# A change to a kernel

A Trainium2 kernel in raw Bass. Each change is traced through the code before it is run; then its result is given, and at the end why.

## The inputs

From the reference program:

~~~python
D_MODEL = 1024
BATCH = 1
SEQ = 1024
DEPTH = 1
HEAD_DIM = 64
BLOCK_Q = 128
NORM_EPS = 1e-6
NEG_INF = -1e30
ATTN_SCALE = HEAD_DIM ** -0.5
SWA_HEADS = 4
SWA_KV_HEADS = 2
SWA_GROUP = SWA_HEADS // SWA_KV_HEADS
SWA_WINDOW = 128
FOX_HEADS = 4
SB_HEADS = 4
DSA_HEADS = 4
IDX_HEADS = 4
IDX_DIM = 64
IDX_SCALE = IDX_DIM ** -0.5
DSA_TOPK_MAX = 256
T5_BUCKETS = 32
T5_MAX_DISTANCE = 128
T5_HEADS = SWA_HEADS + DSA_HEADS
N_BRANCHES = 4
BRANCH_WIDTH = 4 * HEAD_DIM
N_GROUPS = 4
EXPERTS_PER_GROUP = 8
N_EXPERTS = N_GROUPS * EXPERTS_PER_GROUP
EXPERT_FF = 512
TOP_K_IN_GROUP = 2
MOE_BLOCK = 128
IN_COLS = sum(IN_SPLITS)
kernel_name = 'hybrid_gated_swa_fox_stickbreak_dsa_hmoe'
_drawn_inputs = setup_inputs
def setup_inputs(seed: int = 0) -> dict:
    key = jax.random.key(seed)
    ks = jax.random.split(key, 17)
    f32 = jnp.float32
    nrm = lambda k, shp: jax.random.normal(k, shp, f32)
    return {
        'x': nrm(ks[0], (BATCH, SEQ, D_MODEL)),
        'norm_mix_g': 1.0 + 0.02 * nrm(ks[1], (DEPTH, D_MODEL)),
        'w_in': nrm(ks[2], (DEPTH, D_MODEL, IN_COLS)) * D_MODEL ** -0.5,
        'forget_bias': jax.random.uniform(ks[3], (DEPTH, FOX_HEADS), f32, 1.0, 5.0),
        'attn_sinks': 0.5 * nrm(ks[4], (DEPTH, SWA_HEADS)),
        'qk_gain': 1.0 + 0.02 * nrm(ks[5], (DEPTH, 3, 2, HEAD_DIM)),
        'w_branch': nrm(ks[6], (DEPTH, N_BRANCHES, BRANCH_WIDTH, D_MODEL)) * BRANCH_WIDTH ** -0.5,
        'w_out': nrm(ks[7], (DEPTH, D_MODEL, D_MODEL)) * D_MODEL ** -0.5,
        't5_table': 0.5 * nrm(ks[8], (T5_BUCKETS, T5_HEADS)),
        'norm_ffn_g': 1.0 + 0.02 * nrm(ks[9], (DEPTH, D_MODEL)),
        'w_router_group': nrm(ks[10], (DEPTH, D_MODEL, N_GROUPS)) * D_MODEL ** -0.5,
        'b_router_group': 0.01 * nrm(ks[11], (DEPTH, N_GROUPS)),
        'w_router_expert': nrm(ks[12], (DEPTH, D_MODEL, N_EXPERTS)) * D_MODEL ** -0.5,
        'b_router_expert': 0.01 * nrm(ks[13], (DEPTH, N_EXPERTS)),
        'w_expert_up': nrm(ks[14], (DEPTH, N_EXPERTS, D_MODEL, 2 * EXPERT_FF)) * D_MODEL ** -0.5,
        'w_expert_down': nrm(ks[15], (DEPTH, N_EXPERTS, EXPERT_FF, D_MODEL)) * EXPERT_FF ** -0.5,
    }
def setup_inputs(seed=0):
    import zlib
    import numpy as np
    out = dict(_drawn_inputs(seed))
    spreads = {}
    factors = {'attn_sinks': 200.0, 'qk_gain': 4.021, 'b_router_group': 10.437, 'b_router_expert': 3.004}
    for name, (base, spread) in spreads.items():
        noise = np.random.default_rng([zlib.crc32(name.encode()), seed]).standard_normal(out[name].shape)
        drawn = base * np.exp(spread * noise) if base else spread * noise
        out[name] = jnp.asarray(drawn.astype(out[name].dtype))
    for name, factor in factors.items():
        out[name] = (out[name] * factor).astype(out[name].dtype)
    return out
~~~

## The kernel

This version passes the check below. Parts that the changes do not touch are left out, as marked.

~~~python
from contextlib import ExitStack, contextmanager
import numpy as np
import concourse.bass as bass
from concourse import mybir
ALU = mybir.AluOpType
ACT = mybir.ActivationFunctionType
AX = mybir.AxisListType.X
F32 = mybir.dt.float32
FR = mybir.dt.float32r
BF16 = mybir.dt.bfloat16
I32 = mybir.dt.int32
U32 = mybir.dt.uint32
P = 128
D = 1024
T = 1024
KC = D // P
NT = T // P
HALF = 512
HD = 64
# ... lines 20 to 37 left out
GROUPS, PER_GROUP, EXPERTS, FF = 4, 8, 32, 512
MAX_BLOCKS = 48
SLOTS = (MAX_BLOCKS + 4) * P
PAIR, RING, RAW = 2, 4, 12
UP_PAIRS, DOWN_PAIRS = KC // PAIR, FF // P // PAIR
PAIRS = UP_PAIRS + DOWN_PAIRS
FOUND = 5
# ... lines 45 to 49 left out
    def sem(name):
        made.append(nc.alloc_semaphore(name))
        return made[-1]
# ... lines 53 to 78 left out
def build(nc, a, out):
# ... lines 80 to 89 left out
    with ExitStack() as top:
        ident = top.enter_context(nc.sbuf_tensor("ident", [P, P], F32))
        lg = top.enter_context(nc.sbuf_tensor("lg", [P, NT, 36], F32))
        sem = top.enter_context(semaphores(nc))
        ring = WeightRing(nc, sem, next_address(nc))
        landed = [[sem(f"{name}_stored{s}") for s in range(2)] for name in ("x2", "h2")]
        g_stored = [sem(f"gates_stored{s}") for s in range(2)]
        with ExitStack() as joint:
            with ExitStack() as mem:
# ... lines 99 to 112 left out
                mix(nc, a, sem, block, logged, ident, lg, slots_qk, selm, sel_at, oh_at, oh, ol, qkh, qkl, vtok, crow,
                    gatesT, out, h2d, landed, ring, g_stored, last_gate, stream.fg_at)
            ring.add_parts(nc, top)
            eblk = top.enter_context(nc.sbuf_tensor("eblk", [1, MAX_BLOCKS + 2], I32))
            pairs = top.enter_context(nc.sbuf_tensor("pairs", [1, 1], I32))
            route_and_experts(nc, a, sem, block, logged, ident, lg, eblk, pairs, slots, h2d, out, ring, landed)
# ... lines 119 to 134 left out
GATE_PIECE = V_PIECES + QK_CHUNKS
# ... lines 136 to 139 left out
def project(nc, a, ident, hT, stream, selm, sel_at, qkh, qkl, vtok):
# ... lines 141 to 144 left out
    with ExitStack() as c:
        sb = lambda n, s, d=F32: c.enter_context(nc.sbuf_tensor(n, s, d))
        sem = c.enter_context(semaphores(nc))
        raw, wh, wl = stream.raw, stream.wh, stream.wl
        w_loaded, w_high, w_low = stream.w_loaded, stream.w_high, stream.w_low
        xt = [sb(f"pj_x{s}", [P, D]) for s in range(3)]
# ... lines 151 to 176 left out
        r = xt[0:2]
# ... lines 178 to 233 left out
        def _(sp):
            def load_x(t):
                if t >= 3:
                    sp.wait_ge(x_turned, t - 2)
                sp.dma_start(xt[t % 3][:, :], x[t]).then_inc(x_loaded[t % 3], 16)
# ... lines 239 to 262 left out
            sp.dma_start(g[:, :], a["norm_mix_g"].to_broadcast([P, D])).then_inc(g_loaded, 16)
# ... lines 264 to 301 left out
        def _(pool):
# ... lines 303 to 316 left out
            def low(p):
                pool.wait_ge(w_high, p + 1)
                hi, lo, src = parts_of(p)
                pool.tensor_tensor(lo, src, hi.bitcast(F32), ALU.subtract).then_inc(w_low, 1)
            for p in range(pieces):
                low(p)
        @block.scalar
        def _(act):
            act.preload_act_table_set("natural_log_exp_and_others")
            def root(t):
                act.wait_ge(x_loaded[t % 3], 16 * (t // 3 + 1))
                act.activation(ob[:, :], xt[t % 3][:, :], ACT.Square, accum_out=ss[:, t:t + 1]).then_inc(x_act, 1)
# ... lines 329 to 424 left out
        def _(dve):
            dve.wait_ge(g_loaded, 16)
            def scale_x(t):
                dve.wait_ge(x_act, 3 * t + 3)
                dve.scalar_tensor_tensor(xt[t % 3][:, :], xt[t % 3][:, :], rs[:, t:t + 1], g[:, :], ALU.mult,
                                         ALU.mult).then_inc(x_scaled, 1)
            def h_lo(t):
                dve.wait_ge(h_high, t + 1)
                hi, lo = (n[:, :, t * P:(t + 1) * P] for n in hT)
                dve.tensor_tensor(lo, pt[t % 2][:, :, :], hi.bitcast(F32), ALU.subtract).then_inc(h_low, 1)
# ... lines 435 to 445 left out
            def square_low(k, h):
                dve.wait_ge(sq_high, place_in_normed(k) * 2 + h + 1)
                dve.tensor_tensor(sq_lo[h][:, :], sq[h][:, :], sq_hi[h][:, :].bitcast(F32), ALU.subtract).then_inc(sq_low, 1)
# ... lines 449 to 466 left out
            def out_low(k):
                dve.wait_ge(o_high, k + 1)
                dve.tensor_tensor(ol[:, :], ob[:, :], oh[:, :].bitcast(F32), ALU.subtract).then_inc(o_low, 1)
# ... lines 470 to 525 left out
        def _(pe):
            pe.wait_ge(consts, 6)
            def turn_x(t):
# ... lines 529 to 531 left out
                for k in range(KC):
                    last = pe.transpose(pt[t % 2][:, k, :], xt[t % 3][:, k * P:(k + 1) * P], ident[:, :])
# ... lines 534 to 639 left out
def select_and_gate(nc, a, sem, block, hT, stream, slots, selm, sel_at, qkh, qkl, gatesT, crow, t5line, g_stored):
    with ExitStack() as c:
# ... lines 642 to 681 left out
        place = lambda k: (GATE_PIECE + k) % 3
# ... lines 683 to 701 left out
        def _(sp):
            def load(k):
                sp.wait_ge(w_low, GATE_PIECE + k - 2)
                sp.dma_start(raw[place(k)][:, :], a["w_gate"][k]).then_inc(w_loaded[place(k)], 16)
# ... lines 706 to 712 left out
            sp.dma_start(slots.far[:, :], a["t5_table"][last:last + 1, NH:2 * NH].to_broadcast([P, NH])).then_inc(bias_loaded, 16)
            sp.dma_start(slots.sink[:, :], a["attn_sinks"][0:1, 0:NH].to_broadcast([P, NH])).then_inc(bias_loaded, 16)
# ... lines 715 to 725 left out
        def _(pool):
# ... lines 727 to 733 left out
            def low(k):
                pool.wait_ge(w_high, GATE_PIECE + k + 1)
                w2 = wh[side(k)][:, :, :].rearrange("p k n -> p (k n)")
                pool.tensor_tensor(wl[side(k)][:, :, :].rearrange("p k n -> p (k n)"), raw[place(k)][:, :],
                                   w2.bitcast(F32), ALU.subtract).then_inc(w_low, 1)
            low(2)
            low(3)
            pool.wait_ge(lines_out, 2)
            pool.dma_start(t5line.rearrange("v h n -> h v n"), lines[:, :, :]).then_inc(lines_stored, 16)
            low(4)
# ... lines 744 to 748 left out
            low(5)
            low(6)
# ... lines 751 to 757 left out
            low(7)
            low(8)
# ... lines 760 to 762 left out
            low(9)
            low(10)
# ... lines 765 to 767 left out
            low(11)
# ... lines 769 to 772 left out
            for k in range(12, NG):
                low(k)
            pool.wait_ge(c_stored, 16 * C_STORES)
        @block.scalar
        def _(act):
# ... lines 778 to 783 left out
            def high(k):
                act.wait_ge(w_loaded[place(k)], raw_count(k))
                act.wait_ge(gated, k * 2 - 2)
                act.activation(wh[side(k)][:, :, :], raw[place(k)][:, :].rearrange("p (k n) -> p k n", k=KC),
# ... lines 788 to 795 left out
        def _(dve):
# ... lines 797 to 806 left out
            dve.tensor_tensor(fb[:, :], fb[:, :], fa[:, :], ALU.subtract).then_inc(f_dve, 1)
# ... lines 808 to 812 left out
            dve.tensor_tensor(fhl[:, 1, :], fg[:, :], f32(fhl[:, 0, :]), ALU.subtract).then_inc(f_dve, 1)
# ... lines 814 to 818 left out
            for number, pair in enumerate(PICK_PAIRS):
# ... lines 820 to 843 left out
                if number == 1:
# ... lines 845 to 850 left out
                    for h in range(NH):
                        half = slice(h % 2 * BAND, (h % 2 + 1) * BAND)
                        dve.tensor_scalar(slots.t5[:, NH + h, :], tp[2 + h // 2][:, half], slots.far[:, h:h + 1], None,
                                          ALU.subtract).then_inc(tiles_made, 1)
# ... lines 855 to 883 left out
        self.sem, self.n = sem, 0
# ... lines 885 to 889 left out
KINDS = ("sb", "dsa", "swa", "fox")
# ... lines 891 to 924 left out
        both = c.enter_context(nc.sbuf_tensor(f"at_qk{numbers[0]}", [P, 2, 4, T], FR, side="right"))
# ... lines 926 to 955 left out
def mix(nc, a, sem, block, logged, ident, lg, slots, selm, sel_at, oh_at, oh, ol, qkh, qkl, vtok, crow, gatesT, out, h2d, landed, ring, gates_stored, last_gate, weights_end):
# ... lines 957 to 975 left out
    ORDER = [branch[kind] for kind in KINDS]
    NB = len(ORDER)
# ... lines 978 to 980 left out
    with ExitStack() as c:
# ... lines 982 to 1026 left out
        class Split:
            def __init__(self, name, high_at, low_at):
                self.raw = over(f"{name}_raw", [P, T], low_at)
                self.high = over(f"{name}_high", [P, T], high_at, FR)
                self.low = over(f"{name}_low", [P, T], low_at, FR)
        wb = [Split("mg_wb0", keep_at, keep_at + ROW), Split("mg_wb1", slots.t5_at, slots.t5_at + ROW)]
        slot_2 = slots.shared_at[1]
        wo = [Split(f"or_wo{k}", at, at + ROW) for k, at in enumerate((t_at, slot_2, slot_2 + 2 * ROW, x_at, pT_at, v_at))]
        wo += wb
        o_raw = over("mg_o_raw", [P, KC, T], oh_at + KC * ROW)
        second_pair = o_raw[:, 2 * branch["fox"], :].rearrange("p (i n) -> p i n", i=NT)
# ... lines 1038 to 1046 stand in the diff
        g = in_oh("or_g", 10)
        assert ring.raw_at[IN_ROUTE[1]] + 2 * ROW <= oh_at
        assert oh_at + 11 * ROW <= ring.raw_at[IN_ROUTE[2]] and ring.raw_at[IN_ROUTE[3]] + 2 * ROW <= oh_at + 2 * KC * ROW
        yp = [t_all[:, :, :, :].rearrange("p s b n -> p (s b n)"), o_all[:, :, :].rearrange("p s n -> p (s n)")]
        tp = s_ps[0]
        lp = [s_ps[1][:, s * HALF:s * HALF + P] for s in range(2)]
        v_loaded = {kind: sem(f"at_v_loaded_{kind}") for kind in KINDS}
        logits = sem("at_logits")
        soft = sem("at_soft_sb")
        scanned = sem("at_scanned_sb")
# ... lines 1057 to 1121 left out
        def o_parts(g):
            pair, half, _ = groups[g][2]
            H = 2 * pair
# ... lines 1125 to 1128 left out
        def _(sp):
            def load_v(kind):
                first, last = v_head(kind, 0) * (HD + 1), (v_head(kind, NH - 1) + 1) * (HD + 1)
                place, h = v_place[kind]
                at = h * (HD + 1)
                sp.dma_start(place[:, :, at:at + last - first], vtok[:, first:last].rearrange("(b p) d -> p b d", p=P)).then_inc(v_loaded[kind], 16)
            def load_wb(k):
                sp.dma_start(wb[k % 2].raw[:, :], a["w_br"][k]).then_inc(wb_loaded[k % 2], 16)
            def load_gate(n):
                k, j = divmod(n, NB)
                sp.dma_start(gt[n % 4], gatesT[k * 4 + ORDER[j]]).then_inc(g_loaded[n % 4], 16)
            def load_wo(k):
                sp.dma_start(wo[k].raw[:, :], a["w_out"][:, k, :]).then_inc(wo_loaded[k], 16)
            def load_x(tile):
                sp.dma_start(xt[tile % 2][:, :], x_in[tile]).then_inc(x_loaded[tile % 2], 16)
# ... lines 1144 to 1186 left out
            sp.dma_start(br[:, :], a["b_router"].to_broadcast([P, 36])).then_inc(small_loaded, 16)
# ... lines 1188 to 1190 left out
            sp.dma_start(g[:, :], a["norm_ffn_g"].to_broadcast([P, D])).then_inc(small_loaded, 16)
            for tile in range(NT):
# ... lines 1193 to 1196 left out
                sp.dma_start(tiles(out)[tile], x2[s][:, :]).then_inc(x2_stored[s], 16)
                if tile == LAST:
                    for j in range(UP_PAIRS, PAIRS):
                        load_pair(sp, a, ring, PAIRS + j, 0, j)
                sp.wait_ge(h2_made, tile + 1)
                sp.dma_start(tiles(h2d)[tile], h2[s][:, :]).then_inc(h2_stored[s], 16)
                if 1 <= tile <= len(IN_ROUTE):
                    load_pair(sp, a, ring, IN_ROUTE[tile - 1], 0, tile - 1)
        @block.gpsimd
        def _(pool):
# ... lines 1207 to 1215 left out
            for n in o_group.values():
                after_group(pool, copied, n)
                hi, lo, raw = o_parts(n)
                pool.tensor_tensor(lo, raw, hi.bitcast(F32), ALU.subtract).then_inc(o_low, 1)
# ... lines 1220 to 1223 left out
        def _(act):
# ... lines 1225 to 1230 left out
            def weigh(u):
                kind, W = kind_of(u), len(keys(u)) * P
                done = weighed
                nm = negmax[u % 4][:, 0:1]
                after(act, shaped, u)
                if kind == "dsa":
                    act.activation(x[u % 2][:, 0:W], x[u % 2][:, 0:W], ACT.Exp, bias=nm, scale=-1.0).then_inc(done, 1)
                    return
                after_keys(act, turned, u - 2)
                if kind == "fox":
                    act.activation(x[u % 2][:, 0:W], s_ps[u % 2][:, 0:W], ACT.Exp, bias=nm).then_inc(done, 1)
                else:
                    act.activation(t[u % 2][:, BAND - W:BAND + 1], x[u % 2][:, BAND - W:BAND + 1], ACT.Exp, bias=nm,
                                   scale=-1.0, accum_out=den[u % 4][:, :]).then_inc(done, 1)
# ... lines 1245 to 1249 left out
            def copy_turned(g, u):
                _, b, n = groups[g]
                done = copied
                after_group(act, turned, g)
                if b is None:
                    hi, _, raw = o_parts(g)
                    act.activation(hi, flat(t_ps[g % 2]), ACT.Copy)
                    act.activation(raw, flat(t_ps[g % 2]), ACT.Copy).then_inc(done, 1)
# ... lines 1258 to 1260 left out
                act.activation(pT[u % 2][:, b:b + n, :], t_ps[g % 2][:, 0:n, :], ACT.Copy).then_inc(done, 1)
# ... lines 1262 to 1304 left out
            def square(tile, cols, total, made_):
                act.wait_ge(x2_made, made_)
                act.activation(junk[:, cols], x2[tile % 2][:, cols], ACT.Square, accum_out=total).then_inc(squared, 1)
# ... lines 1308 to 1330 left out
        def _(dve):
# ... lines 1332 to 1334 left out
            def shape(u):
# ... lines 1336 to 1338 left out
                S, X = s_ps[u % 2], x[u % 2]
                peak = negmax[u % 4][:, :]
                done = shaped
                if kind == "fox":
                    after(dve, logits, u)
                    dve.tensor_reduce(peak, S[:, 0:W], AX, ALU.max, negate=True).then_inc(done, 1)
                    return
                if kind == "sb":
# ... lines 1347 to 1356 left out
                    dve.tensor_tensor(X[:, 0:W], keep[u % 2][:, T - W + 1:T + 1], keep[u % 2][:, T - W:T],
                                      ALU.subtract).then_inc(done, 1)
                    return
                after_keys(dve, turned, u - 2)
                if kind == "swa":
# ... lines 1362 to 1364 left out
                    bias_and_peak(X[:, BAND - W:BAND], S[:, 0:W], slots.t5[:, h, BAND - W:], slots.sink_neg[:, h:h + 1],
                                  peak).then_inc(done, 1)
# ... lines 1367 to 1369 left out
                if i < 2:
                    bias_and_peak(X[:, 0:W], S[:, 0:W], T5[:, BAND - W:], -PICKED, peak).then_inc(done, 1)
# ... lines 1372 to 1377 left out
                bias_and_peak(X[:, n0:W], X[:, n0:W], sel[:, n0:W], part[u % 2][:, 0:1], peak).then_inc(done, 1)
            def finish(u):
# ... lines 1380 to 1383 left out
                place = o[:, i, H % 2 * HD:(H % 2 + 1) * HD]
                done = finished
# ... lines 1386 to 1389 left out
                chain.did(dve.reciprocal(rden[u % 2][:, :], total))
                chain.wait(dve)
                dve.tensor_scalar(place, O[:, 0:HD], rden[u % 2][:, 0:1], None, ALU.mult).then_inc(done, 1)
            def low_part(pair):
                return dve.tensor_tensor(pair.low[:, :], pair.raw[:, :], pair.high[:, :].bitcast(F32), ALU.subtract)
# ... lines 1395 to 1401 left out
            def parts(tile, k0=0, k1=KC):
# ... lines 1403 to 1410 left out
                dve.tensor_tensor(ml[s][:, k0:k1, :], here, mh[s][:, k0:k1, :].bitcast(F32), ALU.subtract).then_inc(m_low, 1)
# ... lines 1412 to 1453 left out
            dve.tensor_tensor(wr[:, :, :], wr[:, :, :], gcol[:, :].unsqueeze(2).to_broadcast([P, KC, P]), ALU.mult).then_inc(scaled, 1)
            def add_x(tile, cols, n):
# ... lines 1456 to 1463 left out
                dve.tensor_tensor(x2[s][:, cols], yp[s][:, cols], xt[s][:, cols], ALU.add).then_inc(x2_made, 1)
            def norm(tile):
# ... lines 1466 to 1470 left out
                dve.scalar_tensor_tensor(h2[s][:, :], x2[s][:, :], rs[:, tile:tile + 1], g[:, :], ALU.mult, ALU.mult).then_inc(h2_made, 1)
# ... lines 1472 to 1490 left out
        def _(pe):
# ... lines 1492 to 1564 left out
            def branch_product(n):
                k, j = divmod(n, NB)
                b = ORDER[j]
# ... lines 1568 to 1575 left out
                weights = [(wb[k % 2].high[:, at:at + P], wb[k % 2].low[:, at:at + P]) for at in (2 * b * P, (2 * b + 1) * P)]
# ... lines 1577 to 1586 left out
            def partial(tile, k, h, first, final):
# ... lines 1588 to 1591 left out
                pe.matmul(bank, mh[s][:, k, :], wo[k].low[:, cols], start=False, stop=False)
                return pe.matmul(bank, ml[s][:, k, :], wo[k].high[:, cols], start=False, stop=final)
            def turn_x2(tile, k0, k1, n):
# ... lines 1595 to 1597 left out
                for k in range(k0, k1):
                    last = pe.transpose(tp[:, k * P:(k + 1) * P], x2[tile % 2][:, k * P:(k + 1) * P], ident[:, :])
# ... lines 1600 to 1637 left out
                    last = partial(LAST, k, h, k == 0, k == KC - 1)
                    if k == KC - 1:
                        last.then_inc(projected, 1)
                    if h == 0 and k == 3:
                        turn_x2(LAST - 1, 0, KC, LAST)
                    if h == 1 and k == 1:
                        route(LAST - 1, 0, KC, LAST)
                    if h == 1 and k == 5:
                        turn_x2(LAST, 0, KC // 2, NT)
            turn_x2(LAST, KC // 2, KC, NT + 1)
# ... lines 1648 to 1654 stand in the diff
        self.raw = [nc.alloc_sbuf_tensor_at(f"ex_raw{g}", [P, PAIR, D], F32, offset=self.raw_at[g]) for g in range(RAW)]
        self.base, self.end = base, base + RAW * size
        self.w_loaded = [sem(f"ex_w_loaded{g}") for g in range(RAW)]
        self.w_high = sem("ex_w_high")
        self.w_low = sem("ex_w_low")
        self.used = sem("ex_used")
    def add_parts(self, nc, c):
        sb = lambda n, s, d=F32: c.enter_context(nc.sbuf_tensor(n, s, d))
        assert next_address(nc) == self.base
        sb("ex_raw_place", [P, (self.end - self.base) // 4])
# ... lines 1665 to 1668 left out
def load_pair(sp, a, ring, slot, e, j):
    view = a["w_expert"]
    src = view[e] if isinstance(e, int) else view[bass.ds(e, 1)].rearrange("a j p f -> (a j) p f")
    sp.dma_start(ring.raw[slot][:, :, :].rearrange("p k f -> p (k f)"), src[j]).then_inc(ring.w_loaded[slot], 16)
def split_high(act, ring, slot, r):
    act.activation(ring.wh[r][:, :, :], ring.raw[slot][:, :, :], ACT.Copy).then_inc(ring.w_high, 1)
def split_low(dve, ring, slot, r):
    dve.tensor_tensor(ring.wl[r][:, :, :], ring.raw[slot][:, :, :], ring.wh[r][:, :, :].bitcast(F32),
                      ALU.subtract).then_inc(ring.w_low, 1)
def route_and_experts(nc, a, sem, block, logged, ident, lg, eblk, pairs, slots, h2d, out, ring, landed):
    with ExitStack() as c:
# ... lines 1680 to 1683 left out
        gs = sb("rt_gs", [P, NT, GROUPS])
# ... lines 1685 to 1689 left out
        gsum = sb("rt_gsum", [P, NT, 1])
        pg = sb("rt_pg", [P, NT, 1])
        ein = sb("rt_ein", E8)
        esc = sb("rt_esc", E8)
        eoh = [sb(f"rt_eoh{k}", E8) for k in range(2)]
        ratio = sb("rt_ratio", [P, NT, 1])
        rsum = sb("rt_rsum", [P, NT, 1])
        rinv = sb("rt_rinv", [P, NT, 1])
        full = sb("rt_full", [P, 2, NT, EXPERTS], BF16)
        ones = sb("rt_ones", [P, P], BF16)
        before = sb("rt_before", [P, P], BF16)
# ... lines 1701 to 1706 left out
        near = sb("rt_near", [P, NT, FOUND], BF16)
        near_pos = esc[:, :, 0:FOUND]
        gate_near, gate_rest = ein[:, 0:2, :], ein[:, 2:4, :]
        found = sb("rt_found", [P, FOUND], I32)
        gate_part = sb("rt_gate_part", [P, 2, NT, 3], BF16)
        gate_found = sb("rt_gate_found", [P, 2])
        pos = sb("rt_pos", [P, 2, NT], I32)
        entry = sb("rt_entry", [P, 2, NT, 2], I32)
# ... lines 1715 to 1728 left out
        wh, wl = ring.wh, ring.wl
        w_loaded, w_high, w_low, used = ring.w_loaded, ring.w_high, ring.w_low, ring.used
# ... lines 1731 to 1747 left out
        ids_ps = c.enter_context(nc.psum_tensor("rt_ids", [P, FOUND + 3, 2], F32))
# ... lines 1749 to 1755 left out
        near_ranks = gp[:, 0:NT * FOUND].rearrange("p (t b) -> p t b", t=NT)
        gates_at = ids_ps[:, FOUND:, :].rearrange("p a n -> p (a n)").rearrange("p (b n) -> p b n", b=2)
        cmp = xa[1][:, 512:768].rearrange("p (e t) -> p e t", e=EXPERTS)
        ranks = yp[:, 0:NT * EXPERTS].rearrange("p (t e) -> p t e", t=NT)
        sums = yp[:, HALF:HALF + NT * EXPERTS].rearrange("p (t e) -> p t e", t=NT)
        row = ap_[0:1, 0, :]
        consts = sem("rt_consts")
        zeroed = sem("rt_zeroed")
        d = sem("rt_d")
        e_done = sem("rt_e_done")
        summed_up = sem("rt_summed_up")
        ranked = sem("rt_ranked")
        near_ranked = sem("rt_near_ranked")
        ids_summed = sem("rt_ids_summed")
# ... lines 1770 to 1775 stand in the diff
        planned = sem("rt_planned")
        emptied = sem("rt_emptied")
        placed = sem("rt_placed")
        cleared = sem("ex_cleared")
        ids_x_loaded = [sem(f"ex_ids_x_loaded{s}") for s in range(2)]
        ids_o_loaded = [sem(f"ex_ids_o_loaded{s}") for s in range(2)]
        gathered = [sem(f"ex_gathered{s}") for s in range(2)]
        scattered = [sem(f"ex_scattered{s}") for s in range(2)]
        wait_carrier = sem("ex_wait_carrier")
        x_turned = sem("ex_x_turned")
# ... lines 1786 to 1797 left out
        last_made = sem("ex_last_made")
        sv = slots.rearrange("(b p) a -> b p a", p=P)
        trips = lambda eng: eng.value_load(pairs[0:1, 0:1], min_val=EXPERTS // 2 - 1, max_val=MAX_BLOCKS // 2 - 1)
        position = lambda b, j: (b + 1) * PAIRS + j
        place = lambda s, j: ((s + 1) % 2 * PAIRS + j) % RAW
        SKIPPED = UP_PAIRS
        LAST_SLOT = place(1, PAIRS - 1)
        LAST_RING = LAST_SLOT % RING
        CONSTS = 16
        marks = {}
# ... lines 1808 to 1820 stand in the diff
            def step(b, s):
                e = expert(b + 1)
                for j in range(PAIRS):
                    if j == UP_PAIRS:
                        e = expert(b)
                    sp.wait_ge(w_low, position(b, j) - RAW + 1)
                    load_pair(sp, a, ring, place(s, j), e, j)
            with sp.Fori(0, n) as it:
                step(it * 2 + 1, 1)
                step(it * 2 + 2, 0)
            e = expert(n * 2 + 1)
            for j in range(UP_PAIRS, PAIRS):
                sp.wait_ge(w_low, position(n * 2 + 1, j) - RAW + 1)
                load_pair(sp, a, ring, place(1, j), e, j)
            for s in range(2):
                sp.wait_ge(gathered[s], n * 16 + 32)
# ... lines 1837 to 1840 left out
                sp.wait_ge(scattered[s], n * 16 + 16)
                sp.sem_inc(wait_carrier, 1)
        @block.vector
        def _(dve):
            dve.wait_ge(logged, NT)
            dve.sem_inc(scaled, 1)
            dve.sem_inc(ring.w_low, FIRST)
            done = [0]
            def step(ins):
                done[0] += 1
# ... lines 1851 to 1857 stand in the diff
            e = lg[:, :, GROUPS:GROUPS + EXPERTS].rearrange("p t (q j) -> p t q j", q=GROUPS)
            def first_max(oh, scores, top, rank, work, k):
                step(dve.tensor_tensor(work, scores, bc(top, [P, NT, k]), ALU.is_equal))
                step(dve.tensor_tensor(work, work, rank.unsqueeze(1).to_broadcast([P, NT, k]), ALU.mult))
                step(dve.tensor_reduce(peak[:, :, :], work, AX, ALU.max))
                step(dve.tensor_tensor(oh, work, bc(peak[:, :, :], [P, NT, k]), ALU.is_equal))
            def spread(k):
                step(dve.tensor_tensor(full[:, k, :, :].rearrange("p t (q j) -> p t q j", q=GROUPS),
                                       eoh[k][:, :, :].unsqueeze(2).to_broadcast(QJ),
                                       goh[:, :, :].unsqueeze(3).to_broadcast(QJ), ALU.mult))
            dve.wait_ge(consts, 2)
            step(dve.tensor_reduce(m0[:, :, :], g, AX, ALU.max))
            step(dve.tensor_tensor(gs[:, :, :], g, bc(m0[:, :, :], G4), ALU.subtract))
            marks["group"] = done[0]
            first_max(goh[:, :, :], g, m0[:, :, :], rank4[:, :], esc[:, :, 0:GROUPS], GROUPS)
            step(dve.tensor_tensor(by_group, e, goh[:, :, :].unsqueeze(3).to_broadcast(QJ), ALU.mult))
            step(dve.tensor_reduce(ein[:, :, :].unsqueeze(3), by_group.rearrange("p t q j -> p t j q"), AX, ALU.add))
            step(dve.tensor_reduce(m1[:, :, :], ein[:, :, :], AX, ALU.max))
            first_max(eoh[0][:, :, :], ein[:, :, :], m1[:, :, :], rank8[:, :], esc[:, :, :], PER_GROUP)
            step(dve.scalar_tensor_tensor(ein[:, :, :], eoh[0][:, :, :], PICKED, ein[:, :, :], ALU.mult, ALU.add))
            step(dve.tensor_reduce(m2[:, :, :], ein[:, :, :], AX, ALU.max))
            first_max(eoh[1][:, :, :], ein[:, :, :], m2[:, :, :], rank8[:, :], esc[:, :, :], PER_GROUP)
            step(dve.tensor_tensor(near_pos[:, :, :], eoh[0][:, :, 0:FOUND], eoh[1][:, :, 0:FOUND], ALU.add))
            step(dve.tensor_tensor(near[:, :, :], near_pos[:, :, :], goh[:, :, 0:1].to_broadcast([P, NT, FOUND]), ALU.mult))
            marks["near"] = done[0]
            for k in range(2):
                spread(k)
            marks["full"] = done[0]
            step(dve.tensor_tensor(ratio[:, :, :], m2[:, :, :], m1[:, :, :], ALU.subtract))
            marks["ratio"] = done[0]
            def find(b):
                step(dve.tensor_tensor(at_spot[b], spot[:, :].unsqueeze(1).to_broadcast([P, NT, P]),
                                       near_pos[:, :, b:b + 1].to_broadcast([P, NT, P]), ALU.is_equal))
                marks["at_spot", b] = done[0]
            def number_tokens(b):
                dve.wait_ge(ids_summed, b + 1)
                dve.tensor_scalar(found[:, b:b + 1], ids_at[b][:, 0:1], ids_at[b][:, 1:2], float(T), ALU.add,
                                  ALU.add).then_inc(ids_ready, 1)
            def low_in_route(p):
                dve.wait_ge(ring.w_high, p + 1)
                split_low(dve, ring, p, p % RING)
            def low(b, s, j, skipped=0):
                dve.wait_ge(w_high, position(b, j) + 1 - skipped)
                split_low(dve, ring, place(s, j), place(s, j) % RING)
            def x_lo(b, s):
                dve.wait_ge(x_high, b + 1)
                dve.tensor_tensor(xl[s][:, :, :], xp[:, :, :], xh[s][:, :, :].bitcast(F32), ALU.subtract).then_inc(x_low, 1)
            def gate_up(b, last_up):
                dve.wait_ge(silu_done, b + 1)
                dve.wait_ge(used, last_up)
                dve.tensor_tensor(act_[:, :], upp[:, :], gl[:, :], ALU.mult).then_inc(act_made, 1)
            def a_lo(b, high=ah, low=al):
                dve.wait_ge(a_high, b + 1)
                dve.tensor_tensor(low[:, 0:FC, :], ap_[:, :, :], high[:, 0:FC, :].bitcast(F32), ALU.subtract).then_inc(a_low, 1)
            def rows_low():
                for part in range(2):
                    rows = slice(part * KC // 2, (part + 1) * KC // 2)
                    dve.wait_ge(first_high, part + 1)
                    dve.tensor_tensor(xl[0][:, rows, :], xp[:, rows, :], xh[0][:, rows, :].bitcast(F32),
                                      ALU.subtract).then_inc(first_low, 1)
# ... lines 1918 to 1925 left out
            marks["near_pos"] = done[0]
# ... lines 1927 to 1929 left out
            step(dve.tensor_reduce(count[:, :].unsqueeze(2), sums.rearrange("p t e -> p e t"), AX, ALU.add))
            step(dve.tensor_tensor(cmp, count[:, :].unsqueeze(2).to_broadcast(S),
                                   steps[:, :].unsqueeze(1).to_broadcast(S), ALU.is_gt))
            number_tokens(0)
            step(dve.tensor_reduce(nblk[:, :].unsqueeze(2), cmp, AX, ALU.add))
            find(1)
            step(dve.tensor_tensor_scan(bend[:, :], nblk[:, :], nblk[:, :], 0.0, ALU.add, ALU.max))
            step(dve.scalar_tensor_tensor(bcmp[:, :], bend[:, :], bcol[:, 0:1], stride[:, :], ALU.is_le, ALU.mult))
            step(dve.tensor_reduce(ebcol[:, :], bcmp[:, :], AX, ALU.add))
            step(dve.tensor_tensor(ebcol[:, :], ebcol[:, :], own[:, :], ALU.add))
            marks["ebcol"] = done[0]
            step(dve.tensor_tensor(halfc[:, :], bend[0:1, EXPERTS - 1:EXPERTS].to_broadcast([1, MAX_BLOCKS // 2]),
# ... lines 1942 to 1947 stand in the diff
            low_in_route(IN_ROUTE[0])
            number_tokens(2)
            step(dve.tensor_tensor(base[:, :], bend[:, :], nblk[:, :], ALU.subtract))
            step(dve.scalar_tensor_tensor(base[:, :], base[:, :], float(P), to_end[:, :], ALU.mult, ALU.add))
            dve.wait_ge(ranked, 1)
            E = [P, NT, EXPERTS]
            step(dve.scalar_tensor_tensor(slot, ranks, P - 0.5, base[:, :].unsqueeze(1).to_broadcast(E), ALU.is_ge, ALU.mult))
            step(dve.tensor_tensor(slot, slot, ranks, ALU.add))
            step(dve.tensor_tensor(slot, slot, first[:, :].unsqueeze(1).to_broadcast(E), ALU.add))
            number_tokens(3)
# ... lines 1958 to 1994 stand in the diff
            dve.wait_ge(planned, 1)
            n = trips(dve)
            with dve.Fori(0, n) as it:
                for s in range(2):
                    b = it * 2 + s
                    low(b, s, 3)
                    a_lo(b)
                    low(b, s, 4)
                    low(b, s, 5)
                    x_lo(b + 2, s)
                    low(b + 1, 1 - s, 0)
                    gate_up(b + 1, position(b, UP_PAIRS))
                    low(b + 1, 1 - s, 1)
                    low(b + 1, 1 - s, 2)
            low(n * 2, 0, 3)
            a_lo(n * 2)
            low(n * 2, 0, 4)
            low(n * 2, 0, 5)
            gate_up(n * 2 + 1, position(n * 2, UP_PAIRS))
            low(n * 2 + 1, 1, UP_PAIRS, SKIPPED)
            a_lo(n * 2 + 1, xh[0], xl[0])
            for i in range(PAIR):
                dve.wait_ge(w_high, position(n * 2 + 1, UP_PAIRS + 1) + 1 + i - SKIPPED)
                dve.tensor_tensor(wl[LAST_RING][:, i, :], ring.raw[LAST_SLOT][:, i, :],
                                  wh[LAST_RING][:, i, :].bitcast(F32), ALU.subtract).then_inc(w_low, 1)
        @block.gpsimd
        def _(pool):
            def const(ins):
                ins.then_inc(consts, 1)
# ... lines 2024 to 2048 left out
            for q in range(2):
                const(pool.iota(entry[:, q, :, 0], pattern=[[P, NT]], base=0, channel_multiplier=1))
            pool.dma_start(slots.rearrange("(p n) a -> p n a", p=P), empty[:, :, :]).then_inc(emptied, 16)
            pool.sem_inc(ring.w_loaded[0], 16)
            pool.sem_inc(ring.w_loaded[1], 16)
# ... lines 2054 to 2058 left out
            def gather(s, loads):
                pool.wait_ge(ids_x_loaded[s], loads)
                pool.sem_inc(wait_carrier, 1)
                pool.indirect_dma_start(xg[s][:, :], None, h2d[:, :],
                                        bass.IndirectOffsetOnAxis(ap=ids_x[s][:, 0:1], axis=0), **rows).then_inc(gathered[s], 16)
# ... lines 2064 to 2067 left out
                    ap=ids_o[s][:, 0:1] if ids is None else ids, axis=0), xa[s][:, :], None, compute_op=ALU.add, **rows).then_inc(scattered[s], 16)
            def gather_found(b):
                pool.wait_ge(ids_ready, b + 1)
                pool.indirect_dma_start(xg[b % 2][:, :], None, h2d[:, :],
                                        bass.IndirectOffsetOnAxis(ap=found[:, b:b + 1], axis=0), **rows).then_inc(gathered[b % 2], 16)
            def note(q, tiles):
                for t in tiles:
                    pool.indirect_dma_start(slots[:, :], bass.IndirectOffsetOnAxis(ap=pos[:, q, t:t + 1], axis=0),
                                            entry[:, q, t, :], None).then_inc(placed, 16)
            pool.wait_ge(cleared, 2)
# ... lines 2078 to 2092 stand in the diff
            gather_found(4)
            note(1, range(4, NT))
            pool.wait_ge(placed, 16 * 2 * NT)
            load_ids(ids_x[1], 5, ids_x_loaded[1])
            def rows_ahead(b, s, it):
                pool.wait_ge(x_turned, b + 3)
                pool.sem_inc(wait_carrier, 1)
                gather(s, it * 16 + 16 * s)
                pool.wait_ge(gathered[1 - s], it * 16 + 32 + 16 * s)
                pool.sem_inc(wait_carrier, 1)
# ... lines 2103 to 2125 left out
        def _(act):
            act.wait_ge(logged, NT)
            act.sem_inc(ring.w_high, FIRST)
            act.preload_act_table_set("natural_log_exp_and_others")
            def high_in_route(p):
                act.wait_ge(ring.w_loaded[p], 16)
                split_high(act, ring, p, p % RING)
            act.wait_ge(d, marks["group"])
            act.activation(gs[:, :, :], gs[:, :, :], ACT.Exp).then_inc(e_done, 1)
            for p in IN_ROUTE[:3]:
                high_in_route(p)
            act.wait_ge(d, marks["ratio"])
            act.activation(rinv[:, :, :], ratio[:, :, :], ACT.Exp).then_inc(e_done, 1)
# ... lines 2139 to 2146 left out
            act.wait_ge(d, marks["near_pos"])
# ... lines 2148 to 2151 left out
            def high(b, s, j, loads):
                act.wait_ge(w_loaded[place(s, j)], loads)
                act.wait_ge(used, position(b, j) - RING + 1)
                split_high(act, ring, place(s, j), place(s, j) % RING)
# ... lines 2156 to 2166 left out
            def scale(b, s, it, last_down):
                if isinstance(it, int):
                    act.wait_ge(gates_ready, 1)
                    act.wait_ge(ids_summed, FOUND)
                    gates = gate_found[:, s:s + 1]
                else:
                    act.wait_ge(ids_o_loaded[s], it * 16)
                    act.wait_ge(scattered[s], it * 16)
                    gates = ids_o[s][:, 1:2].bitcast(F32)
                act.wait_ge(used, last_down)
                act.activation(xa[s][:, :], yp[:, :], ACT.Copy, scale=gates).then_inc(scaled, 1)
# ... lines 2178 to 2190 left out
            def trip(it):
                for s in range(2):
# ... lines 2193 to 2202 left out
                    scale(b, s, it, position(b, PAIRS))
# ... lines 2204 to 2210 left out
            def last_wait(j):
                act.wait_ge(w_loaded[place(1, j)], loads(n, 1))
                act.wait_ge(used, position(n * 2, j - 1))
            last_wait(UP_PAIRS)
            split_high(act, ring, place(1, UP_PAIRS), place(1, UP_PAIRS) % RING)
            silu(n * 2 + 1)
            a_hi(n * 2 + 1, xh[0])
            last_wait(UP_PAIRS + 1)
            for i in range(PAIR):
                act.activation(wh[LAST_RING][:, i, :], ring.raw[LAST_SLOT][:, i, :], ACT.Copy).then_inc(w_high, 1)
            scale(n * 2, 0, n, position(n * 2, PAIRS))
# ... lines 2222 to 2229 left out
        def _(pe):
            pe.wait_ge(logged, NT)
            pe.sem_inc(ring.used, FIRST)
            flat = lambda ap: ap.rearrange("p t e -> p (t e)")
            pe.wait_ge(consts, CONSTS)
            pe.wait_ge(d, marks["near"])
            pe.matmul(near_ranks, before[:, :], near[:, :, :], start=True, stop=False, skip_group_check=True)
            for t in range(NT - 1):
                earlier = near[:, t:t + 1, :].to_broadcast([P, NT - 1 - t, FOUND])
# ... lines 2239 to 2241 left out
            pe.wait_ge(d, marks["full"])
# ... lines 2243 to 2247 left out
            for t in range(NT - 1):
                for k in range(2):
                    earlier = full[:, k, t:t + 1, :].to_broadcast([P, NT - 1 - t, EXPERTS])
# ... lines 2251 to 2253 left out
            def sum_ids(b):
                if b < 2:
                    pe.wait_ge(d, marks["at_spot", b])
                else:
                    pe.wait_ge(spotted, b - 1)
                if b:
                    pe.wait_ge(ids_ready, b)
# ... lines 2261 to 2263 left out
            def sum_gates(b):
                for t in range(NT):
                    last = pe.matmul(gates_at[:, b, :], at_spot[b][:, t, :], gate_part[:, b, t, :],
# ... lines 2267 to 2270 left out
            pe.wait_ge(d, marks["ebcol"])
# ... lines 2272 to 2280 left out
            def turn_x(b, s, gathers):
                pe.wait_ge(gathered[s], gathers)
# ... lines 2283 to 2300 left out
            def up(b, s, first, r0, between=None):
# ... lines 2302 to 2304 left out
                for j in range(UP_PAIRS):
                    pe.wait_ge(w_low, first + j + 1)
                    products((r0 + j) % RING, (gp[:, :], upp[:, :]), (xh[s], xl[s]), j * PAIR, j, j == UP_PAIRS - 1, g_made)
                    if between is not None:
                        between(j)
            def down(b, s, between=None):
                pe.wait_ge(a_low, b + 1)
                pe.wait_ge(scaled, b + 1)
                for j in range(UP_PAIRS, PAIRS):
                    pe.wait_ge(w_low, position(b, j) + 1)
                    products(place(s, j) % RING, (yp[:, 0:HALF], yp[:, HALF:D]), (ah, al), (j - UP_PAIRS) * PAIR, j, j == PAIRS - 1)
# ... lines 2316 to 2323 left out
            pe.wait_ge(gathered[0], 16)
# ... lines 2325 to 2327 left out
                    last.then_inc(first_turned, 1)
            sum_ids(4)
            keep_busy(1)
            pe.wait_ge(first_turned, 2)
            pe.sem_inc(x_turned, 1)
            pe.wait_ge(planned, 1)
            pe.wait_ge(ids_ready, FOUND - 1)
            for j in range(UP_PAIRS):
                if j % 2 == 0:
                    pe.wait_ge(first_low, j // 2 + 1)
# ... lines 2338 to 2344 stand in the diff
            pe.wait_ge(planned, 1)
            n = trips(pe)
            with pe.Fori(0, n) as it:
                for s in range(2):
                    b = it * 2 + s
                    up(b + 1, 1 - s, position(b, 0), place(s, 0), lambda j: turn_x(b + 2, s, it * 16 + 32) if j == 1 else None)
                    down(b, s)
                    turn_a(b + 1)
            up(n * 2 + 1, 1, position(n * 2, 0), place(0, 0))
            down(n * 2, 0, lambda j: turn_a(n * 2 + 1) if j == UP_PAIRS else None)
            pe.wait_ge(a_low, n * 2 + 2)
            pe.wait_ge(w_low, position(n * 2 + 1, UP_PAIRS) + 1 - SKIPPED)
            for k in range(FC):
                r = place(1, UP_PAIRS + k // PAIR) % RING
                if k >= PAIR:
                    pe.wait_ge(w_low, position(n * 2 + 1, UP_PAIRS + 1) + 1 + k - PAIR - SKIPPED)
# ... lines 2361 to 2367 left out
def lay_out(inputs):
    offs = np.cumsum([0, 256, 128, 128, 256, 256, 256, 4, 256, 256, 256, 256, 64, 64, 256, 64, 4, 4096])
    (a_q, a_k, a_v, f_q, f_k, f_v, f_g, s_q, s_k, s_v, d_q, d_k, d_v, i_q, i_k, i_w, gates) = offs[:-1]
# ... lines 2371 to 2380 left out
    w_gate = w[:, gates:].reshape(KC, P, 4, KC, P).transpose(3, 2, 1, 0, 4).reshape(4 * KC, P, KC * P)
# ... lines 2382 to 2402 left out
    w_expert = np.concatenate([in_pairs(inputs["w_expert_up"], UP_PAIRS), in_pairs(inputs["w_expert_down"], DOWN_PAIRS)],
# ... lines 2404 to 2429 left out
~~~

## The check

Each version is built for the chip and then run in the instruction-level simulator with its race detector on. The run must end, and the outputs must be finite and agree with the reference within bounds. A version can fail by a data race, a semaphore race, a deadlock, NaN or inf, wrong values, a read of memory that it has not written, or a refusal by the build. The simulator fills memory that was never written with NaN and refuses most reads of bytes that still belong to an earlier tile.

## Change 1, to the kernel above

~~~diff
--- before.py
+++ after.py
@@ -1038,9 +1038,9 @@
         place_of = lambda H: second_pair if HEADS[H][0] == "sb" and H // 2 % 2 else o
         place_before = lambda pair: {1: None, 2: 0}.get(pair, pair - 1)
         in_oh = lambda name, n: over(name, [P, D], oh_at + n * ROW)
-        xt = [in_oh(f"or_x{s}", s) for s in range(2)]
-        x2 = [in_oh(f"or_x2{s}", 2 + s) for s in range(2)]
-        h2 = [in_oh(f"or_h2{s}", 4 + s) for s in range(2)]
+        xt = [in_oh(f"or_x{s}", 5 * s) for s in range(2)]
+        x2 = [in_oh(f"or_x2{s}", 1 + s) for s in range(2)]
+        h2 = [in_oh(f"or_h2{s}", 3 + s) for s in range(2)]
         junk = in_oh("or_junk", 6)
         wr = over("or_wr", [P, KC, P], oh_at + 7 * ROW)
         hT = [over(f"or_hT{s}", [P, KC, P], oh_at + (8 + s) * ROW) for s in range(2)]
@@ -1648,7 +1648,7 @@
             route(LAST, 0, KC // 2, NT)
             route(LAST, KC // 2, KC, NT + 1)
 class WeightRing:
-    ORDER = (2, 3, 0, 1, 6, 7, 8, 9, 4, 5, 10, 11)
+    ORDER = (2, 3, 0, 1, 9, 6, 7, 8, 4, 5, 10, 11)
     def __init__(self, nc, sem, base):
         size = PAIR * D * 4
         self.raw_at = {g: base + n * size for n, g in enumerate(self.ORDER)}
@@ -1770,6 +1770,7 @@
         ids_ready = sem("rt_ids_ready")
         measured = sem("rt_measured")
         spotted = sem("rt_spotted")
+        gate_made = sem("rt_gate_made")
         gates_summed = sem("rt_gates_summed")
         gates_ready = sem("rt_gates_ready")
         row_made = sem("rt_row_made")
@@ -1808,13 +1809,13 @@
         @block.sync
         def _(sp):
             sp.wait_ge(logged, NT)
+            for j in range(UP_PAIRS - 1):
+                load_pair(sp, a, ring, place(0, j), 1, j)
             for stored in landed:
                 for s in range(2):
                     sp.wait_ge(stored[s], 16 * NT // 2)
-            for j in range(UP_PAIRS):
-                if j == UP_PAIRS - 1:
-                    sp.wait_ge(gathered[0], 16)
-                load_pair(sp, a, ring, place(0, j), 1, j)
+            sp.wait_ge(gathered[0], 16)
+            load_pair(sp, a, ring, place(0, UP_PAIRS - 1), 1, UP_PAIRS - 1)
             sp.wait_ge(planned, 1)
             n = trips(sp)
             expert = lambda b: sp.value_load(eblk[0:1, bass.ds(b, 1)], min_val=0, max_val=EXPERTS - 1)
@@ -1851,7 +1852,7 @@
                 ins.then_inc(d, 1)
                 dve.wait_ge(d, done[0])
             bc = lambda ap, shape: ap.to_broadcast(shape)
-            gate = [entry[:, k, :, 1:2].bitcast(F32) for k in range(2)]
+            gate = [entry[:, 0, :, 1:2].bitcast(F32)]
             G4 = [P, NT, GROUPS]
             QJ = [P, NT, GROUPS, PER_GROUP]
             g = lg[:, :, 0:GROUPS]
@@ -1942,6 +1943,9 @@
                                    evens[:, :], ALU.is_gt))
             step(dve.tensor_reduce(half[:, :], halfc[:, :], AX, ALU.add))
             step(dve.tensor_scalar(pairs[:, :], half[:, :], -1.0, None, ALU.add))
+            dve.wait_ge(gate_made, 4)
+            step(dve.reciprocal(gate[0], pg[:, :, :]))
+            marks["gate"] = done[0]
             number_tokens(1)
             dve.wait_ge(row_made, 1)
             dve.tensor_copy(eblk[:, :], row[:, 0:MAX_BLOCKS + 2]).then_inc(planned, 1)
@@ -1958,37 +1962,18 @@
             step(dve.tensor_tensor(prod, full[:, :, :, :], slot.unsqueeze(1).to_broadcast([P, 2, NT, EXPERTS]), ALU.mult))
             step(dve.tensor_reduce(posf[:, :, :].unsqueeze(3), prod, AX, ALU.add))
             rows_low()
+            x_lo(1, 1)
+            low(0, 0, 0)
+            gate_up(0, position(0, 0))
+            low(0, 0, 1)
             floor_of = lambda out_, n: step(dve.tensor_scalar(out_, posf[:, :, :], 1.0 / n, 0.5 / n - 0.5, ALU.mult, ALU.add))
             floor_of(pos[:, :, :], P)
             floor_of(round_of[:, :, :], SPREAD)
             step(dve.tensor_scalar(posf[:, :, :], posf[:, :, :], float(IN_ROW), None, ALU.mult))
             step(dve.scalar_tensor_tensor(posf[:, :, :], pos[:, :, :], float(P - IN_ROW), posf[:, :, :], ALU.mult, ALU.add))
             step(dve.scalar_tensor_tensor(pos[:, :, :], round_of[:, :, :], 1.0 - P, posf[:, :, :], ALU.mult, ALU.add))
-            dve.wait_ge(e_done, 2)
-            step(dve.tensor_reduce(gsum[:, :, :], gs[:, :, :], AX, ALU.add))
-            step(dve.reciprocal(pg[:, :, :], gsum[:, :, :]))
-            step(dve.tensor_scalar(rsum[:, :, :], rinv[:, :, :], 1.0, None, ALU.add))
-            step(dve.reciprocal(rsum[:, :, :], rsum[:, :, :]))
-            step(dve.tensor_tensor(gate[0], pg[:, :, :], rsum[:, :, :], ALU.mult))
-            step(dve.tensor_tensor(gate[1], gate[0], rinv[:, :, :], ALU.mult))
-            marks["entry"] = done[0]
-            chosen = lambda k: eoh[k][:, :, 0:2].rearrange("p t b -> p b t")
-            gate_of = lambda k: entry[:, k, :, 1].bitcast(F32).unsqueeze(1).to_broadcast([P, 2, NT])
-            step(dve.tensor_tensor(gate_rest[:, :, :], chosen(0), gate_of(0), ALU.mult))
-            step(dve.tensor_tensor(gate_near[:, :, :], chosen(1), gate_of(1), ALU.mult))
-            step(dve.tensor_tensor(gate_near[:, :, :], gate_near[:, :, :], gate_rest[:, :, :], ALU.add))
+            marks["pos"] = done[0]
             number_tokens(4)
-            gates = gate_near[:, :, :]
-            for m in range(3):
-                step(dve.tensor_copy(gate_part[:, :, :, m], gates if m == 0 else gate_rest[:, :, :]))
-                if m < 2:
-                    step(dve.tensor_tensor(gate_rest[:, :, :], gates if m == 0 else gate_rest[:, :, :],
-                                           gate_part[:, :, :, m], ALU.subtract))
-            marks["gates"] = done[0]
-            x_lo(1, 1)
-            low(0, 0, 0)
-            gate_up(0, position(0, 0))
-            low(0, 0, 1)
             dve.wait_ge(gates_summed, 2)
             dve.tensor_reduce(gate_found[:, :].unsqueeze(2), gates_at, AX, ALU.add).then_inc(gates_ready, 1)
             low(0, 0, 2)
@@ -2078,15 +2063,39 @@
             for stored in landed:
                 for s in range(2):
                     pool.wait_ge(stored[s], 16 * NT // 2)
+            made_ = [0]
+            def make(ins):
+                made_[0] += 1
+                ins.then_inc(gate_made, 1)
+                pool.wait_ge(gate_made, made_[0])
+            pool.wait_ge(e_done, 2)
+            make(pool.tensor_tensor(gs[:, :, 0:2], gs[:, :, 0:2], gs[:, :, 2:4], ALU.add))
+            make(pool.tensor_tensor(gsum[:, :, :], gs[:, :, 0:1], gs[:, :, 1:2], ALU.add))
+            make(pool.tensor_scalar(rsum[:, :, :], rinv[:, :, :], 1.0, None, ALU.add))
+            make(pool.tensor_tensor(pg[:, :, :], gsum[:, :, :], rsum[:, :, :], ALU.mult))
             gather_found(0)
             gather_found(1)
+            gate = [entry[:, k, :, 1:2].bitcast(F32) for k in range(2)]
+            chosen = lambda k: eoh[k][:, :, 0:2].rearrange("p t b -> p b t")
+            gate_of = lambda k: entry[:, k, :, 1].bitcast(F32).unsqueeze(1).to_broadcast([P, 2, NT])
+            pool.wait_ge(d, marks["gate"])
+            make(pool.tensor_tensor(gate[1], gate[0], rinv[:, :, :], ALU.mult))
+            make(pool.tensor_tensor(gate_rest[:, :, :], chosen(0), gate_of(0), ALU.mult))
+            make(pool.tensor_tensor(gate_near[:, :, :], chosen(1), gate_of(1), ALU.mult))
+            make(pool.tensor_tensor(gate_near[:, :, :], gate_near[:, :, :], gate_rest[:, :, :], ALU.add))
+            for m in range(3):
+                whole = gate_rest[:, :, :] if m else gate_near[:, :, :]
+                make(pool.tensor_copy(gate_part[:, :, :, m], whole))
+                if m < 2:
+                    make(pool.tensor_tensor(gate_rest[:, :, :], whole, gate_part[:, :, :, m], ALU.subtract))
+            marks["gates"] = made_[0]
             pool.wait_ge(consts, CONSTS)
             pool.wait_ge(emptied, 16)
             pool.wait_ge(first_turned, 2)
             gather_found(2)
             pool.wait_ge(x_turned, 2)
             gather_found(3)
-            pool.wait_ge(d, marks["entry"])
+            pool.wait_ge(d, marks["pos"])
             note(0, range(NT))
             note(1, range(0, 4))
             pool.wait_ge(x_turned, 3)
@@ -2338,7 +2347,7 @@
                 pe.wait_ge(w_low, FIRST + j + 1)
                 products((FIRST + j) % RING, (gp[:, :], upp[:, :]), (xh[0], xl[0]), j * PAIR, j, j == UP_PAIRS - 1, g_made)
                 between(j)
-            pe.wait_ge(d, marks["gates"])
+            pe.wait_ge(gate_made, marks["gates"])
             for b in range(2):
                 sum_gates(b)
             turn_a(0)
~~~

### Trace

**Step 1. Hunks in order.**
- `xt`, `x2` and `h2` move within the `oh` region: xt rows 0 and 5, x2 rows 1 and 2, h2 rows 3 and 4.
- `WeightRing.ORDER`: slot 9 takes place 4, and slots 6, 7, 8 take places 5, 6, 7.
- New semaphore `gate_made`.
- Sync: slots 6, 7, 8 load before the `landed` waits, and slot 9 loads after them and after `gathered[0]`.
- Vector: the `gate` list keeps only entry 0. A `reciprocal` into it follows `gate_made >= 4`, with `marks["gate"]`.
- Vector: `x_lo(1, 1)`, `low(0,0,0)`, `gate_up(0, ..)` and `low(0,0,1)` move ahead of the floor steps. The gate arithmetic is removed, `marks["pos"]` replaces `marks["entry"]`, and `number_tokens(4)` now follows `pos`.
- Pool: gate arithmetic on gs, gsum, rsum, pg, gate[1], gate_rest, gate_near and gate_part, counted on `gate_made`. `note` waits for `marks["pos"]`.
- PE: before `sum_gates`, the wait on `d` becomes `gate_made >= marks["gates"]`.

**Step 2. Do the early loads overwrite live rows?** UP_PAIRS = 4, DOWN_PAIRS = 2, PAIRS = 6, so `place(0, j)` = 6+j. A slot is 8192 bytes, two rows of 4096. IN_ROUTE is defined in omitted lines. The waits and the pool's increments of `w_loaded[0]` and `w_loaded[1]` fit (2, 3, 4, 5). The asserts then give base+4 rows <= oh_at <= base+5 rows. Slot 6 starts at base+10 rows, at least oh_at+5 rows. x2 and h2 now end at oh_at+5 rows, so their stores are clear of slots 6 to 8. Slot 9, at base+8 to 10 rows, may touch h2[1], and it loads after the `stored` waits.

**Step 3. Are the other rows dead by then?** Slots 6 to 8 cover xt[1], junk, wr, hT and g. Sync has already executed `sp.wait_ge(h2_made, tile + 1)` for tile 7, and h2 is the last reader of g and depends on the squares that write junk. PE's use of wr and hT feeds the logits counted by `logged`. The exact `logged` increment is left out, but `logged >= NT` names all eight tiles. Nothing fails here.

**Step 4. Pool's first four operations.** `pool.wait_ge(e_done, 2)` covers both Exp results, gs and rinv. The halves of gs are summed, then the two columns give gsum; rsum = rinv+1; pg = gsum*rsum. Every `make` waits for its own count. All operands are SBUF, legal for GpSimd, and each core stays in its own partitions. The vector `reciprocal(gate[0], pg)` has shapes [P,8,1] on both sides and follows count 4. Its value 1/(gsum*rsum) equals the old product of reciprocals up to rounding.

**Step 5. Can these waits form a cycle?** Vector waits for count 4 before `number_tokens(1)`. Pool needs `cleared`, the stores and `e_done` 2. ACT's second Exp needs `marks["ratio"]`, which vector passed earlier, and route loads issued in `mix`. The increments of `cleared` are not printed, and the printed vector lines from the new wait onward contain none. `gather_found(0)` needs ids_ready 1, already given by `number_tokens(0)`. `gather_found(1)` needs ids_ready 2, given after the `reciprocal`. Pool then passes `marks["gate"]`. No cycle shows in the printed lines.

**Step 6. The second half on pool.** Counts: gate[1] 5, gate_rest 6, gate_near 7, their sum 8; m=0 copy 9, subtract 10; m=1 copy 11, subtract 12; m=2 copy 13. So PE waits for 13. The m=0 residue is near - part and the m=1 residue is rest - part, as before. The vector block is traced before pool and pool before PE, so each mark exists when read. `entry[:, 0, :, 1]` is the vector's, and `note` follows a later count of `d`. `entry[:, 1, :, 1]` is pool's own, waited for by `make`. Aliases in the left-out declarations cannot be judged.

**Step 7. Moved vector work.** `gate_up(0, position(0, 0))` waits for used >= 6, which is FIRST 2 plus four up pairs. `low(0,0,1)` waits for w_high 8, fed by slot 7, whose load needs only `logged`. `x_lo(1,1)` needs gather 1. None visibly needs `pos`, which pool wants only after `gather_found(3)`. No deadlock arises from the printed lines.

**Step 8. What did the removed PE wait carry?** Formerly `number_tokens(4)` stood before `marks["gates"]`, so `pe.wait_ge(d, marks["gates"])` put `sum_gates` after that PSUM read on the in-order vector queue. Now the wait is on pool's count alone. `number_tokens(4)` reads `ids_at[4]`. `gates_at` is `ids_ps[:, FOUND:, :]` of the tensor `[P, FOUND + 3, 2]`: 8*2 fp32 = 64 bytes, well inside one 2 KiB bank. The definition of `ids_at` is left out; its name, `rt_ids` and the FOUND leading pairs place `ids_at[4]` in the same tensor.

**Step 9. Does another edge restore that order?** Pool's thirteen operations need `ids_ready` only up to 2, through `gather_found(1)`. PE waits for `ids_ready, FOUND - 1` = 4, met by `number_tokens(3)`. `sum_gates(b)` opens directly with its loop of matmuls. `sum_ids(b)` shows the protocol this bank needs: `pe.wait_ge(ids_ready, b)` holds PE until the previous read is over. `sum_gates` would need 5. The hidden `between` may wait for x_low from `x_lo(1,1)`, but that still precedes `number_tokens(4)` on vector.

**Step 10. Do they really come close?** PE finishes the four up pairs, finds gate_made at 13 if pool is done, and issues 2*8 matmuls into `gates_at`. Vector meanwhile waits for silu of those products, multiplies for `gate_up(0)`, runs `low(0,0,1)`, then five position steps, and only then reads `ids_at[4]`. Vector can read while PE writes, or after, and nothing orders the two. The Trainium skill's PSUM page says a TensorE write and a VectorE read of one bank and quadrant collide even at disjoint columns, and that semaphores must guard by bank. Separate columns therefore do not excuse it.

**Step 11. The later read.** `dve.wait_ge(gates_summed, 2)` comes after `number_tokens(4)`, so it protects the gate reduction but not the earlier read.

**Step 12. Weighing.** The memory moves, gate arithmetic and counts hold as far as printed. The lost edge between `number_tokens(4)` and `sum_gates` stands: PE writes and vector reads the `rt_ids` bank unordered. The forecast is a race report on that PSUM bank. The remaining doubt is the unprinted body of `between` and the definition of `ids_at`.

Verdict before the run: it fails with a data race (chance of passing: 7 in 100).

### Result

The version failed with a data race.

~~~text
PsumBankConflict: PSUM bank conflict (core 0): DVE READ(rt_ids) and the earlier PE WRITE(rt_ids) both use PSUM bank 7, partitions 0-31, and nothing orders them: the earlier instruction is PE instruction #5400 and engine DVE is only synchronized with PE instructions through #5384.
Prior Instruction I-12304 :  PE Matmult out=[dt.float32@rt_ids_set+13:[[16, 128], [1, 3]]] in=[dt.bfloat16@rt_gate_part_set+45:[[48, 128], [1, 3]], dt.bfloat16@ex_xa0_set+1920:[[2048, 128], [1, 128]]] start_tensor_calc=False stop_tensor_calc=True tile_size=(128, 128) tile_position=(0, 0)  update:S[rt_gates_summed]++1
Current Instruction I-11389 : DVE TensorScalarPtr wait:S[rt_ids_summed]>=5 out=[dt.int32@rt_found_set+4:[[5, 128], [1, 1]]] in=[dt.float32@rt_ids_set+8:[[16, 128], [1, 1]], dt.float32@rt_ids_set+9:[[16, 128], [1, 1]], 1024] op0=AluOpType.add reverse0=False op1=AluOpType.add reverse1=False apply_transpose=False is_tensor_scalar_addr=False is_scalar_tensor_tensor=False is_tensor_tensor_scan=False negate_second_output=False  update:S[rt_ids_ready]++1
~~~

## Trying a fix

Steps 8 to 10 found this: the PE `Matmult` #5400 updating `rt_gates_summed` is from `sum_gates`, and the DVE read of `rt_ids` is `number_tokens(4)`, synchronized only through #5384. PE must wait for the fifth `ids_ready`; waiting there keeps the moved vector work in place.

~~~diff
--- before.py
+++ after.py
@@ -2349,4 +2349,5 @@
                 between(j)
             pe.wait_ge(gate_made, marks["gates"])
+            pe.wait_ge(ids_ready, FOUND)
             for b in range(2):
                 sum_gates(b)
~~~

Only `number_tokens` raises `ids_ready`, five times, so count 5 puts the last read of `ids_at` before both gate sums. The new risk is a cycle: vector reaches that read after `gate_up(0)` and `low(0, 0, 1)`, which need the up products PE has already issued, not the gate sums. The remaining doubt is left-out code, or a second fault after this point. Chance of passing: 88 in 100.

The patched version passed the check.

The run confirms that waiting for the fifth `ids_ready` removes the report and that no deadlock follows; the patched version was not run on a chip. It cures the fault. It gives up the overlap of `sum_gates` and `turn_a(0)` with the position steps ahead of `number_tokens(4)`. That read could likely stand right after `rows_low()` with the same PE wait kept.

## Why change 1 failed

The rule, from the Trainium skill's PSUM page, is that a TensorE write and a VectorE read of one bank and quadrant need ordering, even at disjoint columns. In the passing kernel, `number_tokens(4)` stood before the last five steps counted by `marks["gates"]`, so `pe.wait_ge(d, marks["gates"])` held PE until that read was over. On a chip an overlap raises `PSUM_COLLISION` and can corrupt the token ids. Whether the two meet depends on timing.

The trace in hindsight. Steps 8 to 10 decided it, and they hold. The counts recompute: `gate_made` reaches 13, `position(0, 0)` is 6, `low(0, 0, 1)` needs 8, and `gates_at` lies in a 64-byte tensor. Step 8 inferred that `ids_at[4]` lies in `rt_ids`, and the message confirms it. Step 9 left the body of `between` open, and the message shows that nothing in it supplies the missing order. Steps 2 and 3 rested on the left-out IN_ROUTE and `logged` increments. The patched version leaves those parts alone and passes, so the simulator found no fault there.

To carry over. When work moves to another engine and a consumer's wait moves with it, list every earlier access that the old in-order count also covered. For PSUM, include reads of other columns in the same bank.
